# A change to a kernel

A Trainium2 kernel in Tile. Each change is traced through the code before it is run; then its result is given, and at the end why.

## The inputs

From the reference program:

~~~python
D_MODEL = 2048
BATCH = 1
SEQ = 256
DEPTH = 2
HEAD_DIM = 128
REL_HEADS = 8
A_HEADS = REL_HEADS
A_KV_HEADS = 2
A_WINDOW = 128
B_HEADS = 8
C_HEADS = REL_HEADS
C_KV_GROUPS = 2
CMP_BLOCK = 32
CMP_STRIDE = 16
CMP_HIDDEN = 256
SEL_BLOCK = 64
N_SELECT = 8
C_WINDOW = 512
D_HEADS = 8
D_CONV = 4
GDN_CHUNK = 64
NUM_BUCKETS = 32
MAX_DISTANCE = 128
D_FF = 11 * D_MODEL // 4
FFN_CONV = 3
Q_BLOCK = 128
EPS = 1e-6
NEG_INF = -1e30
FORCE_SCORE = 1e9
SCALE = HEAD_DIM ** -0.5
EVEN_WIDTH = (A_HEADS + B_HEADS) * HEAD_DIM
ODD_WIDTH = (C_HEADS + D_HEADS) * HEAD_DIM
EVEN_SPLITS = (A_HEADS * HEAD_DIM, A_KV_HEADS * HEAD_DIM, A_KV_HEADS * HEAD_DIM,
               B_HEADS * HEAD_DIM, B_HEADS * HEAD_DIM, B_HEADS * HEAD_DIM, B_HEADS)
ODD_SPLITS = ((C_HEADS * HEAD_DIM,) + (C_KV_GROUPS * HEAD_DIM,) * 6 + (3 * C_HEADS,)
              + (D_HEADS * HEAD_DIM,) * 3 + (D_HEADS, D_HEADS, D_HEADS * HEAD_DIM))
EVEN_COLS = sum(EVEN_SPLITS)
ODD_COLS = sum(ODD_SPLITS)
~~~

The reference program's inputs, by name, type and shape:

~~~text
x: float32 [1, 256, 2048]
rel_bias: float32 [32, 8]
norm_mix: float32 [2, 2048]
norm_ffn: float32 [2, 2048]
norm_final: float32 [2048]
ev_w_in: float32 [1, 2048, 4616]
ev_b_forget: float32 [1, 8]
ev_sinks: float32 [1, 8]
ev_w_out: float32 [1, 2048, 2048]
od_w_in: float32 [1, 2048, 6696]
od_cmp_pos: float32 [1, 2, 32, 128]
od_cmp_w1: float32 [1, 2, 4096, 256]
od_cmp_w2: float32 [1, 2, 256, 128]
od_conv_w: float32 [1, 4, 3072]
od_a_log: float32 [1, 8]
od_dt_bias: float32 [1, 8]
od_gdn_norm: float32 [1, 128]
od_w_out: float32 [1, 2048, 2048]
ffn_w_up: float32 [2, 2048, 11264]
ffn_conv_w: float32 [2, 3, 5632]
ffn_conv_b: float32 [2, 5632]
ffn_w_down: float32 [2, 5632, 2048]
~~~

## The kernel

This version passes the check below. Parts that the changes do not touch are left out, as marked.

~~~python
from contextlib import ExitStack
import numpy as np
import concourse.bass as bass
import concourse.tile as tile
from concourse import mybir
from concourse._compat import with_exitstack
F32 = mybir.dt.float32
F32R = mybir.dt.float32r
I32 = mybir.dt.int32
AF = mybir.ActivationFunctionType
ALU = mybir.AluOpType
PSUM = bass.MemoryType.PSUM
DRAM = bass.MemoryType.DRAM
T = 256
DM = 2048
KT = 16
DFF = 5632
HT = DFF // 128
HH = HT // 2
SCALE = 128 ** -0.5
EPS = 1e-6
NEG = -1e30
DEPTH = 2
NW = 3
PF = (1,)
WI = 2
YR = 4
S1 = 2
S2 = 4
FO = 4
WF = 1
C1 = 2
C2 = 1
C3 = 3
C4 = 1
WC = 1
WN = 2
WQ = 3
FR = 4
FF = 2
W0 = 5
WP = 2
WE = 4
WT = 4
WS = 3
def _t5_bucket(dist):
    n = np.maximum(dist, 0)
    lr = np.log(np.maximum(n, 1).astype(np.float32) / np.float32(16)) / np.float32(np.log(128 / 16))
    large = np.minimum(16 + (lr * np.float32(16)).astype(np.int32), 31)
    return np.where(n < 16, n, large)
def _pack(parts):
    off, cols, o = {}, [], 0
    for name, a in parts:
        b = np.zeros((128, a.shape[1]), np.float32)
        b[:a.shape[0]] = a
        cols.append(b)
        off[name] = (o, a.shape[1])
        o += a.shape[1]
    return np.ascontiguousarray(np.concatenate(cols, 1)), off
def _consts():
# ... lines 61 to 76 left out
    pj = p % 64
    blk = (p[:, None] // 64) == (p[None, :] // 64)
    lv, lvt = [], []
    for s in (1, 2, 4, 8, 16, 32):
        a, b = pj[:, None], i64[None, :]
        same = (a // (2 * s)) == (b // (2 * s))
        lv.append((same & (a % (2 * s) < s) & (b % (2 * s) >= s)).astype(f))
        lvt.append((same & (a % (2 * s) >= s) & (b % (2 * s) < s)).astype(f))
    q = (np.arange(2)[:, None] * 128 + p[None, :])
    c = np.arange(16)
    cm = np.where((16 * c[None, None, :] + 31 <= q[:, :, None]) & (c < 15)[None, None, :], 0.0, NEG)
    c2, o2 = _pack([
# ... lines 89 to 92 left out
        ("cmask", np.concatenate([cm[0], cm[1]], 1).astype(f)),
        ("bones", blk.astype(f)),
        ("lt", np.concatenate([-lvt[0]] + lvt[1:], 1)),
    ])
    c3, o3 = _pack([
        ("btri", (blk & (p[:, None] <= p[None, :])).astype(f)),
        ("half", np.stack([p < 64, p >= 64], 1).astype(f)),
        ("swap", ((p[:, None] + 64) % 128 == p[None, :]).astype(f)),
# ... lines 101 to 104 left out
_VEC = {}
# ... lines 106 to 110 left out
def trunk(ctx, tc, a, out):
    nc = tc.nc
    V, A, G, P = nc.vector, nc.scalar, nc.gpsimd, nc.tensor
    ctx.enter_context(tc.manual_schedule())
    keep = ctx.enter_context(tc.tile_pool(name="keep", bufs=1))
    tmp = ctx.enter_context(tc.tile_pool(name="tmp", bufs=2))
    psm = ctx.enter_context(tc.tile_pool(name="psm", bufs=3, space=PSUM))
    pss = ctx.enter_context(tc.tile_pool(name="pss", bufs=1, space=PSUM))
    dram = ctx.enter_context(tc.tile_pool(name="dram", bufs=1, space=DRAM))
    def big(tag, shape, dt=F32, name=None):
        return keep.tile(shape, dt, tag=tag, name=name or tag)
    def bank(tag):
        return pss.tile([128, 512], F32, tag=tag, name=tag)
    loads, pieces, sides = [], [], []
    state = {"fr": FR, "nl": 0, "ns": 0, "i": 0}
    wf_tiles, sp_tiles = {}, {}
    def issue_load(l):
        src, n = loads[l]
        t = tmp.tile([128, 2048], F32, tag="wf", name="wf", bufs=3)
        nc.sync.dma_start(t[:, :n], src)
        wf_tiles[l] = t
    def split(i):
        pc = pieces[i]
        t = wf_tiles[pc["load"]]
        w = t[:, pc["off"]:pc["off"] + pc["n"]]
        if pc["native"]:
            sp_tiles[i] = (w, None)
            return
        wh = tmp.tile([128, 1024], F32R, tag="wh", name="wh", bufs=NW)
        wl = tmp.tile([128, 1024], F32R, tag="wl", name="wl", bufs=NW)
        n = pc["n"]
        fr = pc["fr"]
        m = n // fr
        def part(c, e):
            A.copy(wh[:, c], w[:, c])
            e.tensor_tensor(wl[:, c], w[:, c], wh[:, c].bitcast(F32), op=ALU.subtract)
        for q in range(fr):
            frags.append(lambda c=slice(q * m, q * m + m if q < fr - 1 else n),
                         e=G if i > 12 and fr == 4 and q in PF else V: part(c, e))
        sp_tiles[i] = (wh, wl)
    frags = []
    def settle():
        while frags:
            frags.pop(0)()
    def step_sides():
        for s in list(sides):
            s[1] -= 1
            if s[1] > 0 or (s[2] is not None and not s[2]()):
                continue
            advance(s)
    def advance(s):
        try:
            r = next(s[0])
        except StopIteration:
            sides.remove(s)
            s[3] = True
            return
        s[2] = r if callable(r) else None
        s[1] = 0 if callable(r) else r
    def side(gen, now=False):
        s = [gen, 0, None, False]
        if now:
            sides.insert(0, s)
            advance(s)
        else:
            sides.append(s)
        return s
    ready = {}
    def start(fn, ps, key):
        g = fn(ps)
        if g is not None:
            s = side(g, True)
            if key is not None:
                ready[key] = s
    def need(key):
        s = ready.pop(key, None)
        if s is not None:
            drain(s)
    def drain(s):
        while not s[3]:
            if s[2] is not None:
                assert s[2]()
            advance(s)
    pending = []
    norm = {"ready": True}
    def flush():
        if pending and norm["ready"]:
            pending.pop(0)()
    def room(n):
        while len(pending) > n:
            if norm["ready"]:
                flush()
            else:
                step_sides()
    def run():
        while state["i"] < len(pieces):
            i = state["i"]
            while state["ns"] < len(pieces) and state["ns"] < i + NW:
                l = pieces[state["ns"]]["load"]
                while state["nl"] < len(loads) and state["nl"] <= l + 2:
                    issue_load(state["nl"])
                    state["nl"] += 1
                split(state["ns"])
                state["ns"] += 1
            if i < 2:
                settle()
            pc = pieces[i]
            if pc["pre"]:
                pc["pre"]()
            wh, wl = sp_tiles.pop(i)
            pc["mm"](wh, wl)
            settle()
            if pc["after"]:
                pending.append(pc["after"])
                flush()
            state["i"] += 1
    def add_piece(load, off, n, mm, after=None, pre=None, native=False):
        pieces.append(dict(load=load, off=off, n=n, mm=mm, after=after, pre=pre, native=native, fr=state["fr"]))
    def hook():
        if frags:
            frags.pop(0)()
        step_sides()
        flush()
    def f_job(src, nk, rhs, evac, pre=None, key=None, tag=None, one=False):
        box = {}
        k0 = 0
        first = True
        while k0 < nk:
            lk = min(16, nk - k0)
            loads.append((src[:, k0:k0 + lk, :].rearrange("p k c -> p (k c)"), lk * 128))
            l = len(loads) - 1
            o = 0
            while o < lk:
                n = min(8, lk - o)
                kk = k0 + o
                def mm(wh, wl, kk=kk, n=n):
                    if kk == 0:
                        if not tag:
                            room(2)
                        box["ps"] = bank(tag) if tag else psm.tile([128, 512], F32, tag="mm", name="mm")
                    ps = box["ps"]
                    for q in range(n):
                        k = kk + q
                        xb = rhs(k)
                        c = slice(q * 128, (q + 1) * 128)
                        if one:
                            P.matmul(ps[:, 0:256], wh[:, c], xb[:, 0, :], start=k == 0, stop=False)
                            P.matmul(ps[:, 0:256], wh[:, c], xb[:, 1, :], start=False, stop=False)
                            P.matmul(ps[:, 0:256], wl[:, c], xb[:, 0, :], start=False, stop=k == nk - 1)
                        else:
                            P.matmul(ps, wh[:, c], xb.rearrange("p a t -> p (a t)"), start=k == 0, stop=False)
                            P.matmul(ps[:, 256:512], wl[:, c], xb[:, 0, :], start=False, stop=k == nk - 1)
                        if q % 2 or q == n - 1:
                            hook()
                last = k0 + o + n == nk
                add_piece(l, o * 128, n * 128, mm, (lambda: start(evac, box["ps"], key)) if last else None,
                          pre if first else None)
                first = False
                o += n
            k0 += lk
    def v_job(src, ncol, xs, evac, pre=None):
        box = {}
        per = 1024 // ncol
        k0 = 0
        while k0 < KT:
            lk = min(2 * per, KT - k0)
            loads.append((src[:, k0:k0 + lk, :].rearrange("p k c -> p (k c)"), lk * ncol))
            l = len(loads) - 1
            o = 0
            while o < lk:
                n = min(per, lk - o)
                kk = k0 + o
                def mm(wh, wl, kk=kk, n=n):
                    if kk == 0:
                        room(1)
                        box["ps"] = [psm.tile([128, 512], F32, tag="mm", name="mm") for _ in range(2)]
                    for q in range(n):
                        k = kk + q
                        c = slice(q * ncol, (q + 1) * ncol)
                        for b in range(2):
                            ps = box["ps"][b][:, :ncol]
                            xh = xs(k)[:, 0, b * 128:(b + 1) * 128]
                            xl = xs(k)[:, 1, b * 128:(b + 1) * 128]
                            P.matmul(ps, xh, wh[:, c], start=k == 0, stop=False)
                            P.matmul(ps, xl, wh[:, c], start=False, stop=False)
                            P.matmul(ps, xh, wl[:, c], start=False, stop=k == KT - 1)
                    hook()
                last = kk + n == KT
                add_piece(l, o * ncol, n * ncol, mm, (lambda: evac(box["ps"])) if last else None,
                          pre if kk == 0 else None)
                o += n
            k0 += lk
    def load_c(src, pack, tag, parts=128):
        t = big(tag, [128, pack.shape[1]], name=tag)
        nc.sync.dma_start(t, src)
        return t
    ident = c0 = big("c0", [128, 128])
    vec = big("vec", [128, _o])
    ones = big("ones", [128, 128])
    hT = big("hT", [128, KT, T])
    G.memset(ones, 1.0)
    nv = _VEC["g"][1]
    nc.scalar.dma_start(vec[:, :nv], a["vec"][:, :nv])
    A.activation(tmp.tile([128, 2], F32, tag="nv", name="warm")[:, :1], ones[:, :1], AF.Square)
    row = big("row", [128, 32])
    nc.scalar.dma_start(row, bass.AP(tensor=a["row"].tensor, offset=a["row"].offset, ap=[[0, 128], [1, 32]]))
    def vc(name, i, w=1):
        o = _VEC[name][0] + i
        return vec[:, o:o + w]
    def cs(t, pack, name, i=0, w=None, rows=128):
        o, n = pack[1][name]
        return t[:rows, o + i:o + i + (w or n)]
    xhl = big("xhl", [128, KT, 2, T], F32R)
    acc = {}
    def split_x(k, gi):
        g = vc("g", gi * 16 + k)
        A.activation(xhl[:, k, 0], hT[:, k], AF.Copy, scale=g)
        V.scalar_tensor_tensor(xhl[:, k, 1], hT[:, k], g, xhl[:, k, 0].bitcast(F32), op0=ALU.mult, op1=ALU.subtract)
    def squares(k):
        h = hT[:, k]
        if k == 0:
            acc["t"] = tmp.tile([128, T], F32, tag="acc", name="acc", bufs=1)
            A.activation(acc["t"], h, AF.Square)
        else:
            q = tmp.tile([128, T], F32, tag="sq", name="sq", bufs=1)
            A.activation(q, h, AF.Square)
            gadd(acc["t"], acc["t"], q)
        acc["n"] = k + 1
    def gmul(out, x, y):
        G.tensor_tensor(out, x, y, op=ALU.mult)
    def gadd(out, x, y):
        G.tensor_tensor(out, x, y, op=ALU.add)
    def rsqrt(y, v, n, it=3):
        t = tmp.tile([128, 16], F32, tag="rs", name="rs", bufs=2)[:, :n]
        V.tensor_scalar(t.bitcast(I32), v.bitcast(I32), 1, None, op0=ALU.logical_shift_right)
        V.tensor_scalar(y.bitcast(I32), t.bitcast(I32), -1.0, float(0x5f3759df), op0=ALU.mult, op1=ALU.add)
        for _ in range(it):
            yield
            V.scalar_tensor_tensor(t, y, -0.5, y, op0=ALU.mult, op1=ALU.mult)
            V.tensor_tensor(t, t, v, op=ALU.mult)
            V.scalar_tensor_tensor(y, t, 1.5, y, op0=ALU.add, op1=ALU.mult)
    def rsqrt_now(*x):
        for _ in rsqrt(*x):
            pass
    R = {}
    def norm_gen(scaled=False, w=4):
        yield lambda: acc.get("n") == KT
        yield w
        acc["n"] = 0
        ps = bank("s4")
        for b in range(2):
            P.matmul(ps[:, b:b + 1], acc["t"][:, b * 128:(b + 1) * 128], ones[:, 0:1], start=True, stop=True)
        v = tmp.tile([128, 2], F32, tag="nv", name="nv")
        col = tmp.tile([128, 2], F32, tag="rcol", name="rcol")
        V.tensor_scalar(v, ps[:, 0:2], 1.0 / DM, EPS, op0=ALU.mult, op1=ALU.add)
        rsqrt_now(col, v, 2)
        yield 2 * w
        ps = bank("s4")
        for b in range(2):
            P.transpose(ps[:, b * 128:(b + 1) * 128], col[:, b:b + 1].to_broadcast([128, 128]), ident)
        bc = tmp.tile([128, T], F32, tag="rbc", name="rbc", bufs=1)
        A.copy(bc, ps[:, :T])
        R["col"], R["bc"] = col, bc
        if scaled:
            bs = tmp.tile([128, T], F32, tag="rbs", name="rbs", bufs=1)
            A.activation(bs, ps[:, :T], AF.Copy, scale=SCALE)
            R["bs"] = bs
        norm["ready"] = True
    def fsum(ps):
        tb = tmp.tile([128, T], F32, tag="tb", name="tb", bufs=2)
        A.copy(tb, ps[:, T:2 * T])
        yield WF
        t = tmp.tile([128, T], F32, tag="ta", name="ta", bufs=2)
        V.tensor_tensor(t, ps[:, :T], tb, op=ALU.add)
        return t
    def to_res(k, gi, scaled):
        def ev(ps):
            t = yield from fsum(ps)
            e = V if k > 12 else G
            if scaled:
                e.tensor_tensor(t, t, R["bc"], op=ALU.mult)
            e.tensor_tensor(hT[:, k], hT[:, k], t, op=ALU.add)
            if gi == "none":
                return
            y = YR if k < 12 else 2
            yield 4 if scaled else y
            if gi is not None:
                split_x(k, gi)
                yield y
            squares(k)
        return ev
    fin = {}
    def to_out(k):
        g = vc("g", 64 + k)
        def ev(ps):
            if k == 0:
                fin["o"] = big("t16_1", [128, KT, T], name="o")
            o = fin["o"][:, k]
            if k == KT - 1:
                fin["ps"] = fps = bank("s4")
                for b in range(2):
                    P.matmul(fps[:, b:b + 1], acc["t"][:, b * 128:(b + 1) * 128], ones[:, 0:1], start=b == 0, stop=False)
                t = tmp.tile([128, T], F32, tag="ta", name="ta", bufs=2)
                V.tensor_tensor(t, ps[:, :T], R["bc"], op=ALU.mult)
                V.tensor_tensor(t, t, hT[:, k], op=ALU.add)
                q = tmp.tile([128, T], F32, tag="sq", name="sq", bufs=1)
                V.tensor_tensor(q, t, t, op=ALU.mult)
# ... lines 418 to 420 left out
            t = yield from fsum(ps)
            gmul(t, t, R["bc"])
            gadd(hT[:, k], hT[:, k], t)
            yield 3
            squares(k)
            A.activation(o, hT[:, k], AF.Copy, scale=g)
        return ev
    def xk(k):
        need(("x", k))
        return xhl[:, k]
    def hsplit(dst_h, dst_l, ps, eng=None):
        A.copy(dst_h, ps)
        (eng or V).tensor_tensor(dst_l, ps, dst_h.bitcast(F32), op=ALU.subtract)
    def softplus(x, n, name):
        t = [tmp.tile([128, n], F32, tag=f"sp{q}", name=f"sp{q}", bufs=1) for q in range(5)]
        na, e, s, s2, p = t
        V.tensor_scalar(na, x, -1.0, None, op0=ALU.mult)
        V.tensor_tensor(na, na, x, op=ALU.min)
        A.activation(e, na, AF.Exp)
        V.tensor_scalar(s2, e, 2.0, None, op0=ALU.add)
# ... lines 441 to 445 left out
            V.scalar_tensor_tensor(p, p, 1.0 / m, s2, op0=ALU.add, op1=ALU.mult)
        V.scalar_tensor_tensor(p, p, 1.0, s, op0=ALU.add, op1=ALU.mult)
        V.tensor_scalar(e, x, 0.0, None, op0=ALU.max)
        res = tmp.tile([128, n], F32, tag=name, name=name, bufs=1)
        V.scalar_tensor_tensor(res, p, 2.0, e, op0=ALU.mult, op1=ALU.add)
        return res
    cb = big("t16_1", [128, _CB[0].shape[1]], name="cb")
    nc.scalar.dma_start(cb[:32], a["cb"][:32])
    rb = tmp.tile([32, 8], F32, tag="rb", name="rb", bufs=1)
    nc.scalar.dma_start(rb, a["rel_bias"])
    scr = [dram.tile([8, 384], F32, name=f"scr{q}") for q in range(2)]
    def bias_gen():
        yield 6
        ps = bank("s0")
        P.matmul(ps[:8, :384], rb, cs(cb, _CB, "onehot", rows=32), start=True, stop=True)
        brow = []
        for q, m in enumerate(("mask_a", "mask_c")):
            brow.append(tmp.tile([8, 384], F32, tag=f"E{q}", name="brow", bufs=1))
            V.tensor_tensor(brow[q], ps[:8, :384], cs(cb, _CB, m, rows=8), op=ALU.add)
        for q in range(2):
            yield 4
            nc.scalar.dma_start(scr[q], brow[q])
        yield 16
        state["bias"] = True
    def load_bias(q, h, tag):
        t = tmp.tile([128, T], F32, tag=tag, name="bias", bufs=1)
        r = scr[q]
        nc.scalar.dma_start(t, bass.AP(tensor=r.tensor, offset=r.offset + h * 384 + 1, ap=[[1, 128], [1, T]]))
        return t
    def last_keys(t, n):
        return bass.AP(tensor=t.tensor, offset=t.offset + n - 1, ap=[t.ap[0], [-1, n]])
    def small(tag, n, bufs=1):
        return tmp.tile([128, n], F32, tag=tag, name=tag, bufs=bufs)
    def head_gen(h, tags, u, q, k, v, add1, add0, oT, extra=None, sink=None):
        S = bank(tags[0])
        last = extra is None
        P.matmul(S[:, 0:T], q[:, 128:256], k, start=True, stop=last)
        if extra:
            el, er = extra
            P.matmul(S[:, 0:T], el[:, 128:256], er, start=False, stop=True)
        P.matmul(S[:, T:384], q[:, 0:128], k[:, 0:128], start=True, stop=last)
        if extra:
            P.matmul(S[:, T:384], el[:, 0:128], er[:, 0:128], start=False, stop=True)
        yield 2
        E = tmp.tile([128, 512], F32, tag=f"E{u}", name="E", bufs=1)
        mx, nm, sm = (small(f"{n}{u}", 2, 1) for n in ("mx", "nm", "sm"))
        V.tensor_tensor_reduce(E[:, 0:T], S[:, 0:T], add1, 1.0, -3e38, ALU.add, ALU.max, mx[:, 0:1])
        V.tensor_tensor_reduce(E[:, T:384], S[:, T:384], add0, 1.0, -3e38, ALU.add, ALU.max, mx[:, 1:2])
        if sink is not None:
            V.tensor_scalar(nm, mx, sink, -1.0, op0=ALU.max, op1=ALU.mult)
        else:
# ... lines 497 to 499 left out
        A.activation(E[:, T:384], E[:, T:384], AF.Exp, bias=nm[:, 1:2], accum_out=sm[:, 1:2])
        if sink is not None:
            es = small(f"es{u}", 2, 1)
            A.activation(es, nm, AF.Exp, bias=sink)
        yield 2
        if sink is not None:
            V.tensor_add(sm, sm, es)
        V.reciprocal(sm, sm)
# ... lines 508 to 514 left out
        PT = tmp.tile([128, 512], F32, tag=f"PT{u}", name="PT", bufs=1)
        A.copy(PT[:, :384], pt[:, :384])
        yield 4
        po = bank(tags[0])
# ... lines 519 to 522 left out
    def even_mixer():
# ... lines 524 to 541 left out
        lsd = tmp.tile([128, 2, 40], F32, tag="lsd", name="lsd", bufs=1)
        G.memset(lsd, 0.0)
        crow = tmp.tile([40, T], F32, tag="cT0", name="crow", bufs=1)
        def c_gen():
# ... lines 546 to 557 left out
            done["c"] = True
        def ev_q(h):
            def ev(ps):
                t = yield from fsum(ps)
                gmul(qa[:, h], t, R["bs"])
                done["qa"] += 1
            return ev
        def ev_k(g):
            def ev(ps):
                t = yield from fsum(ps)
                gmul(ka[:, g], t, R["bc"])
            return ev
        def ev_vaf(ps):
            for b in range(2):
                A.activation(va[:, b], ps[b][:, :256], AF.Copy, scale=R["col"][:, b:b + 1])
                V.scalar_tensor_tensor(fx[:, b * 8:b * 8 + 8], ps[b][:, 256:264], R["col"][:, b:b + 1], bf,
                                       op0=ALU.mult, op1=ALU.add)
            done["va"] = 1
            side(c_gen())
        def ev_vb(n):
            def ev(ps):
                for b in range(2):
                    A.activation(vb[:, b, n * 512:(n + 1) * 512], ps[b], AF.Copy, scale=R["col"][:, b:b + 1])
                done["vb"] += 1
            return ev
        qk = {}
        def ev_qkb(h, j):
            def ev(ps):
                t = yield from fsum(ps)
                if j == 0:
                    qk[h] = tmp.tile([128, 2, T], F32, tag=f"n{h % 4}", name="qkb", bufs=1)
                gmul(qk[h][:, j], t, R["bs"] if j == 0 else R["bc"])
                done["qb"] += j
            return ev
        def a_gen():
            for h in range(8):
                yield lambda: done["qa"] > h and done["va"] and state.get("bias")
                if h == 0:
                    nxt = load_bias(0, 0, "bias0")
# ... lines 597 to 604 left out
        def ep(h):
            G.tensor_copy(el[h % 2][0:8], ident[0:8, h:h + 1].to_broadcast([8, T]))
            V.tensor_scalar(el[h % 2][32:40], crow[32:40], ident[32:40, 32 + h:33 + h], None, op0=ALU.mult)
        def b_gen():
            nonlocal oB
            for h in range(8):
                yield lambda: done["qb"] > h and done["c"]
                if h == 0:
                    oB = big("t16_1", [128, 8, 2, T], F32R, name="oB")
                    ep(0)
                if h < 7:
                    ep(h + 1)
                yield WQ
                e = el[h % 2]
                yield from head_gen(h, ("s2", "s3"), 1, qk[h][:, 0], qk[h][:, 1],
                                    lambda b: vb[:, b, h * 128:(h + 1) * 128],
                                    causal, causal[:, 128:], oB[:, h], extra=(e, er))
        x = xk
        wF, wV0, wV1 = a["w_evF"], a["w_evV0"], a["w_evV1"]
        blk = iter(range(26))
        for g in range(2):
            f_job(wF[next(blk)], 16, x, ev_k(g))
        for h in range(8):
            f_job(wF[next(blk)], 16, x, ev_q(h), tag={1: "s2", 2: "s3"}.get(h))
            if h == 2:
                v_job(wV0, 264, x, ev_vaf)
        ag = side(a_gen())
        for n in range(2):
            v_job(wV1[n], 512, x, ev_vb(n))
        for h in range(8):
            for j in range(2):
                f_job(wF[next(blk)], 16, x, ev_qkb(h, j))
        bg = side(b_gen())
        wo = a["w_evO"]
        for n in range(16):
            f_job(wo[n, :, 0:8], 8, lambda k: oA[:, k], to_res(n, "none", False),
                  pre=(lambda: drain(ag)) if n == 0 else None)
        state["fr"] = FO
        for n in range(16):
            f_job(wo[n, :, 8:16], 8, lambda k: oB[:, k], to_res(n, 2, False), key=("x", n),
                  pre=(lambda: drain(bg)) if n == 0 else None)
    def ffn(l, gi_next):
        wu, wd = a[f"w_up{l}"], a[f"w_dn{l}"]
        state["fr"] = FF
        def hid(half):
            ts = [big("t8_0", [128, 4, 2, T], F32R, name="hid0"), big("t8_1", [128, 4, 2, T], F32R, name="hid1"),
                  big("t8_2", [128, 4, 2, T], F32R, name="hid2"), big("t16_0", [128, 8, 2, T], F32R, name="hid3"),
                  big("t4", [128, 2, 2, T], F32R, name="hid4")]
            return [t[:, q] for t in ts for q in range(t.shape[1])]
        for half in range(2):
            box = {}
            for jj in range(HH):
                j = half * HH + jj
                def ev_u(ps, jj=jj, half=half, box=box):
                    if jj == 0:
                        box["h"] = hid(half)
                    tb = tmp.tile([128, T], F32, tag="tb", name="tb", bufs=2)
                    A.copy(tb, ps[:, T:2 * T])
                    u = tmp.tile([128, T], F32, tag=f"n{jj % 2}", name="u", bufs=1)
                    V.tensor_tensor(u, ps[:, :T], tb, op=ALU.add)
                    box["u"] = u
                def ev_g(ps, jj=jj, j=j, box=box, half=half):
                    u = box["u"]
                    t = yield from fsum(ps)
                    gp = tmp.tile([128, T + 4], F32, tag=f"E{j % 2}", name="gp", bufs=1)
                    G.memset(gp[:, 0:2], 0.0)
                    gmul(gp[:, 2:T + 2], t, R["bc"])
                    yield 4
                    cw = lambda i: vc("fcw", (l * 3 + i) * HT + j)
                    c = tmp.tile([128, T], F32, tag=f"PT{j % 2}", name="cv", bufs=1)
                    A.activation(c, gp[:, 2:T + 2], AF.Identity, scale=cw(2), bias=vc("fcb", l * HT + j))
                    V.scalar_tensor_tensor(c, gp[:, 1:T + 1], cw(1), c, op0=ALU.mult, op1=ALU.add)
                    V.scalar_tensor_tensor(c, gp[:, 0:T], cw(0), c, op0=ALU.mult, op1=ALU.add)
                    yield 2
                    A.activation(c, c, AF.Silu)
                    gmul(u, u, c)
                    yield 2
                    d = box["h"][jj]
                    hsplit(d[:, 0], d[:, 1], u)
                f_job(wu[2 * j], 16, xk, ev_u)
                f_job(wu[2 * j + 1], 16, xk, ev_g, key=("hid", half, jj))
            def hk(k, half=half, box=box):
                need(("hid", half, k))
                return box["h"][k]
            for n in range(16):
                if half and gi_next is None:
                    f_job(wd[half, n], HH, hk, to_out(n), one=n == KT - 1)
                else:
                    f_job(wd[half, n], HH, hk,
                          to_res(n, gi_next if half else "none", True), key=("x", n) if half else None)
    def start_norm(scaled=False):
        def f():
            norm["ready"] = False
            side(norm_gen(scaled))
        return f
    def last_after(fn):
        pc = pieces[-1]
        prev = pc["after"]
        def f():
            prev()
            fn()
        pc["after"] = f
    def odd_mixer():
        state["fr"] = FR
        c2 = c3 = qc = ksw = vsw = oC = gba = gsb = kc = vcc = sc = w2 = hid = ngh = gd_v = None
        done = {"qc": 0, "cmp": False, "tok": False, "nsa": 0, "xpe": 0}
        inv_done, scan_done, v_done, carry, cnt, oD, xpe = {}, {}, {}, {}, {}, {}, {}
        v4 = lambda t: t.rearrange("p (a b) -> p a b", a=4)
        def setup():
# ... lines 714 to 722 left out
            hid = big("chid", [128, 2, 2, 32])
            kvs = big("t8_2", [128, 2048], name="kvs")
            ksw = kvs[:, 0:1024].rearrange("p (g s t) -> p g s t", g=2, s=2)
            vsw = kvs[:, 1024:2048].rearrange("p (b s c) -> p b s c", b=2, s=2)
# ... lines 727 to 741 left out
            for q in range(2):
                r = rg[:, q * 2048:q * 2048 + 2048]
                for n, o, w in (("Kt", 0, 512), ("bV", 512, 512), ("X", 1536, 256), ("AT", 1792, 256)):
                    gd_v.setdefault(n, []).append(v4(r[:, o:o + w]))
                gd_v.setdefault("vT", []).append(v42(r[:, 1024:1536]))
        k2 = lambda n, i=0, w=None: cs(c2, _C2, n, i, w)
        k3 = lambda n, i=0, w=None: cs(c3, _C3, n, i, w)
        def tok_gen():
# ... lines 750 to 761 left out
            bg = tmp.tile([128, 2, 2, 8], F32, tag="bg", name="bg", bufs=1)
# ... lines 763 to 768 left out
            bx = tmp.tile([128, 2, 2, 8], F32, tag="bx", name="bx", bufs=1)
            V.tensor_copy(bx.rearrange("p b s h -> p (b s h)"), ps[:, :32])
            gp = tmp.tile([128, 4, 4], F32, tag="gpl", name="gpl", bufs=1)
# ... lines 772 to 793 left out
        def ev_v0(ps):
            for b in range(2):
                A.activation(vsw[:, b, 0], ps[b][:, :256], AF.Copy, scale=R["col"][:, b:b + 1])
                V.tensor_scalar(gba[:, b], ps[b][:, 256:296], R["col"][:, b:b + 1], None, op0=ALU.mult)
            side(tok_gen())
        def ev_v1(ps):
            for b in range(2):
                A.activation(vsw[:, b, 1], ps[b][:, :256], AF.Copy, scale=R["col"][:, b:b + 1])
        def ev_cmp(j, g):
            def ev(ps):
                t = yield from fsum(ps)
                tk = tmp.tile([128, T], F32, tag=f"E{g}", name="kcm", bufs=1)
                gmul(tk, t, R["bc"])
                yield 2
                if g == 0:
                    xpe[j] = [tmp.tile([128, 16, 2, 16], F32, tag=f"n{2 * j + q}", name="xpe", bufs=1)
# ... lines 810 to 818 left out
        def cmp_piece(j, q, box={}):
            loads.append((a["cw1"][j, :, q * 8:q * 8 + 8, :].rearrange("p k c -> p (k c)"), 2048))
            def mm(w, _):
                if q == 0:
                    wait_for(lambda: done["xpe"] >= 2 * j + 2)
                box["ps"] = psm.tile([128, 512], F32, tag="mm", name="mm")
                for r in range(2):
                    for g in range(4):
                        p = q * 8 + r * 4 + g
                        P.matmul(box["ps"][g * 32:g * 32 + 32, 0:256],
                                 xpe[j][p // 16][:, p % 16].rearrange("p g c -> p (g c)"),
                                 w[:, (r * 4 + g) * 256:(r * 4 + g + 1) * 256],
                                 start=r == 0, stop=r == 1, tile_position=(0, g * 32))
                hook()
            def after():
                if q == 0:
                    xpe[j, "s"] = tmp.tile([128, T], F32, tag=f"bias{j}", name="cpa", bufs=1)
                    A.copy(xpe[j, "s"], box["ps"][:, 0:256])
                else:
                    V.tensor_tensor(xpe[j, "s"], box["ps"][:, 0:256], xpe[j, "s"], op=ALU.add)
                if q == 3:
                    side(cmp_gen(xpe[j, "s"], j))
# ... lines 841 to 867 left out
        def nsa_gen(u, tag, tE, tP, tC, tB):
# ... lines 869 to 872 left out
            while heads:
# ... lines 874 to 880 left out
                CT = big(tC, [16, T], name="cT") if tC[0] == "g" else tmp.tile([16, T], F32, tag=tC, name="cT", bufs=1)
                yield 2
                for qb in range(2):
                    q = qc[:, h, qb * 128:qb * 128 + 128]
                    n = 128 * (qb + 1)
                    S = bank(tag)
# ... lines 887 to 897 left out
                    E = tmp.tile([128, 512], F32, tag=tE, name="En", bufs=1)
# ... lines 899 to 921 left out
                    PT = tmp.tile([128, 512], F32, tag=tP, name="PTn", bufs=1)
# ... lines 923 to 936 left out
        def ev_conv(h, s):
            p, hh = divmod(h, 2)
            def ev(ps):
                if hh == 0 and s == 2:
                    wait_for(lambda: p < 2 or v_done.get(p - 2))
                return conv(ps)
            def conv(ps):
                kq, vT = gd_v["kq"][p], gd_v["vT"][p % 2]
                t = yield from fsum(ps)
                gp = tmp.tile([128, T + 4], F32, tag=("E0", "E1", "n2")[s], name="gp", bufs=1)
# ... lines 947 to 950 left out
                c = tmp.tile([128, T], F32, tag=("PT0", "PT1", "n3")[s], name="cv", bufs=1)
# ... lines 952 to 964 left out
        def ev_z(h):
            p, hh = divmod(h, 2)
            def ev(ps):
                wait_for(lambda: scan_done.get(p) and (h or len(scan_done) == 4))
                if h == 0:
                    oD["t"] = big("t16_1", [128, 8, 2, T], F32R, name="oD")
                return zz(ps)
            def zz(ps):
                t = yield from fsum(ps)
                z = tmp.tile([128, T], F32, tag=f"E{1}", name="z", bufs=1)
                gmul(z, t, R["bc"])
                yield 2
                th = tmp.tile([128, T], F32, tag="sq", name="th", bufs=1)
# ... lines 978 to 990 left out
        def inv_gen(p, ta, tb):
            yield lambda: cnt.get(p, 0) == 6 and done["tok"] and (p < 2 or scan_done.get(p - 2))
            K, vT = gd_v["kq"][p], gd_v["vT"][p % 2]
            S_ = lambda n: sc[n][:, p]
# ... lines 995 to 1010 left out
            for w, t in enumerate((tk, tq)):
                for c in range(4):
                    sq = tmp.tile([128, 128], F32, tag="gsq", name="gsq", bufs=1)
# ... lines 1014 to 1027 left out
            rg = tmp.tile([128, 8, 64], F32, tag="gsq", name="grg", bufs=1)
# ... lines 1029 to 1036 left out
            D = big("g0", [128, 4, 64], name="gD")
# ... lines 1038 to 1048 left out
            M = big("g1", [128, 4, 64], name="gM")
            V.tensor_tensor(M, v4(pr[:, 256:512]), D, op=ALU.mult)
            gmul(M, M, bc4(k2("strict")))
            U = big("g2", [128, 4, 64], name="gU")
            AT = gd_v["AT"][p % 2]
# ... lines 1054 to 1057 left out
            X = gd_v["X"][p % 2]
# ... lines 1059 to 1062 left out
            def pairmm(ps, l, r):
                for c in range(4):
                    for e in range(2):
                        q = slice(e * 64, e * 64 + 64)
                        P.matmul(ps[q, c], l[q, c], r[q, c], start=True, stop=True)
            def part(t, h, s):
                if h is None:
                    return t.rearrange("p c (g s) -> p c g s", s=s)
                return t.rearrange("p c (g t s) -> p c g t s", t=2, s=s)[:, :, :, h]
# ... lines 1072 to 1075 left out
            L = big("g1", [128, 4, 64], name="gL")
            A.copy(L, v4(pl[:, 0:256]))
            lv = lambda i_: bc4(k2("lt", i_ * 64, 64))
            Ls = tmp.tile([128, 4, 64], F32, tag="gLs", name="gLs", bufs=1)
            gmul(Ls, L, lv(1))
            yield 2
            XT = big("g0", [128, 4, 64], name="gXT")
            V.tensor_tensor(XT, L, lv(0), op=ALU.mult)
            V.tensor_tensor(XT, XT, bc4(k2("id2")), op=ALU.add)
            for i_ in range(1, 6):
# ... lines 1086 to 1089 left out
                Y = big("g2", [128, 4, 64], name="gY")
                A.copy(Y, py)
                if i_ < 5:
                    Ls = tmp.tile([128, 4, 64], F32, tag="gLs", name="gLs", bufs=1)
# ... lines 1094 to 1104 left out
        def scan_gen(p, ta, tb):
            yield lambda: inv_done.get(p)
            K, Kt, bV, X, AT, sR, so = carry.pop(p)
            S_ = lambda n: sc[n][:, p]
            St = None
            ss = small("gss", 4, 1)
            O = gd_v["O"][p]
            yield 2
            for c in range(4):
                if c:
# ... lines 1115 to 1119 left out
                    Rr = tmp.tile([128, 128], F32, tag="gR", name="gR", bufs=1)
                    V.scalar_tensor_tensor(Rr, pq[:, 0:128], sR[:, c:c + 1], bV[:, c], op0=ALU.mult, op1=ALU.add)
                    qs = tmp.tile([128, 128], F32, tag="gqs", name="gqs", bufs=1)
# ... lines 1123 to 1130 left out
                vn = tmp.tile([128, 128], F32, tag="gvn", name="gvn", bufs=1)
                A.copy(vn, pv[:, 0:128])
                yield WS
                if c < 3:
# ... lines 1135 to 1138 left out
                    Sn = tmp.tile([128, 2, 128], F32, tag="gS", name="gS")
# ... lines 1140 to 1156 left out
                sqo = tmp.tile([128, 128], F32, tag="gqs", name="gsqo", bufs=1)
# ... lines 1158 to 1175 left out
            OT = O.rearrange("p a (b c) -> p a b c", b=2)
# ... lines 1177 to 1179 left out
        wF = a["w_odF"]
        def ev_kk(s, g):
            def ev(ps):
                t = yield from fsum(ps)
                gmul(ksw[:, g, s], t, R["bc"])
            return ev
        def ev_qc(h):
            def ev(ps):
                t = yield from fsum(ps)
                gmul(qc[:, h], t, R["bs"])
                done["qc"] += 1
            return ev
        def inv_chain():
            for p in range(4):
                yield from inv_gen(p, "s0", "s1")
        def scan_chain():
            for p in range(4):
                yield from scan_gen(p, "s2", "s3")
        heads = list(range(8))
        nsa = []
        def start_gdn():
            side(inv_chain())
            side(scan_chain())
        def start_nsa():
            nonlocal qc
            qc = big("t8_1", [128, 8, T], name="qc")
            for q in ((0, "s0", "n0", "n2", "g0", "bias0"), (1, "s1", "n1", "n3", "g1", "bias1"),
                      (2, "s2", "E0", "PT0", "g2", "gLs")):
                nsa.append(side(nsa_gen(*q)))
        def wait_for(c):
            while not c():
                step_sides()
        def f_next(n, ev, **kw):
            f_job(wF[n], 16, x, ev, **kw)
        kcmp, vcmp, ksel, kwin, qcb, qkv, zb = 0, 2, 4, 6, 8, 16, 40
        for h in range(8):
# ... lines 1216 to 1233 left out
        f_next(qcb + 7, ev_qc(7))
        wo = a["w_odO"]
        def od(k):
            need(("z", k))
            return oD["t"][:, k]
        for n in range(16):
            f_job(wo[n, :, 8:16], 8, od, to_res(n, "none", False))
        state["fr"] = FO
        for n in range(16):
            f_job(wo[n, :, 0:8], 8, lambda k: oC[:, k], to_res(n, 3, False), key=("x", n),
                  pre=(lambda: wait_for(lambda: done["nsa"] == 8)) if n == 0 else None)
    late = [(c0, a["c0"]), (vec[:, nv:], a["vec"][:, nv:])]
    sqs = [big("t8_0", [128, 8, T], name="sqs"), big("t8_1", [128, 8, T], name="sqs")]
    def first_gen():
        f = lambda t: t.rearrange("p a t -> p (a t)")
        s = [f(sqs[q // 2][:, 4 * (q % 2):4 * (q % 2) + 4]) for q in range(4)]
        for q in range(4):
            h = f(hT[:, 4 * q:4 * q + 4])
            if q % 2:
                V.tensor_mul(s[q], h, h)
            else:
                A.activation(s[q], h, AF.Square)
            if q % 2:
                G.tensor_tensor(s[q - 1], s[q - 1], s[q], op=ALU.add)
            yield S1
        yield S2
        V.tensor_add(s[0], s[0], s[2])
        yield 2
        V.tensor_add(s[0][:, 0:512], s[0][:, 0:512], s[0][:, 512:1024])
        acc["t"] = tmp.tile([128, T], F32, tag="acc", name="acc", bufs=1)
        V.tensor_add(acc["t"], s[0][:, 0:256], s[0][:, 256:512])
        yield W0
        acc["n"] = KT
    def boot(gi):
        src, n = loads[0]
        wf_tiles[0] = t = tmp.tile([128, 2048], F32, tag="wf", name="wf", bufs=3)
        state["nl"] = 1
        h = n // 2
        def lx(q):
            nc.sync.dma_start(hT[:, 4 * q:4 * q + 4], a["x"][:, 4 * q:4 * q + 4])
        def sx(q):
            for k in range(4 * q, 4 * q + 4):
                split_x(k, gi)
        lx(0)
        nc.sync.dma_start(t[:, :h], src[:, :h])
        lx(1)
        lx(2)
        nc.sync.dma_start(t[:, h:n], src[:, h:n])
        lx(3)
        issue_load(1)
        state["nl"] = 2
        for d, s in late:
            nc.sync.dma_start(d, s)
        sx(0)
        split(0)
        settle()
        sx(1)
        sx(2)
        split(1)
        settle()
        sx(3)
        state["ns"] = 2
    side(first_gen())
    side(bias_gen())
    start_norm(True)()
    even_mixer()
    last_after(start_norm())
    ffn(0, 1)
    last_after(start_norm(True))
    odd_mixer()
    last_after(start_norm())
    ffn(1, None)
    boot(0)
    run()
    fps = fin["ps"]
    for b in range(2):
        P.matmul(fps[:, b:b + 1], fin["sq"][:, b * 128:(b + 1) * 128], ones[:, 0:1], start=False, stop=b == 1)
    v = tmp.tile([128, 2], F32, tag="nv", name="nv")
    col = tmp.tile([128, 2], F32, tag="rcol", name="rcol")
# ... lines 1313 to 1317 left out
    bs = tmp.tile([128, T], F32, tag="rbc", name="bs", bufs=1)
    A.copy(bs, bc)
    o = fin["o"]
    wide = lambda t, n: t[:, None, :].to_broadcast([128, n, T])
    for q, (k, n) in enumerate(((0, 1), (1, 3), (4, 4), (8, 5))):
        V.tensor_tensor(o[:, k:k + n], o[:, k:k + n], wide(bc, n), op=ALU.mult)
        (nc.scalar, nc.sync)[q % 2].dma_start(out[:, k:k + n], o[:, k:k + n])
        if q == 0:
            gmul(o[:, 13:16], o[:, 13:16], wide(bs, 3))
        if q == 2:
            nc.scalar.dma_start(out[:, 13:16], o[:, 13:16])
def _fblk(w):
    k, n = w.shape
    return np.ascontiguousarray(w.reshape(k // 128, 128, n // 128, 128).transpose(2, 1, 0, 3))
def _vblk(w):
    k, n = w.shape
    return np.ascontiguousarray(w.reshape(k // 128, 128, n).transpose(1, 0, 2))
def _layout(i):
    f = lambda n: np.asarray(i[n])
    d = {}
    d["x"] = np.ascontiguousarray(f("x")[0].T.reshape(KT, 128, T).transpose(1, 0, 2))
    d["c0"], d["c1"], d["cb"], d["c2"] = _C0[0], _C1[0], _CB[0], _C2[0]
    d["c3"] = _C3[0]
# ... lines 1341 to 1348 left out
    w = f("ev_w_in")[0]
    qa, ka, va, qb, kb, vb, fg = np.split(w, np.cumsum((1024, 256, 256, 1024, 1024, 1024))[:6], axis=1)
    qk = np.stack([qb.reshape(DM, 8, 128), kb.reshape(DM, 8, 128)], 2).reshape(DM, 2048)
    d["w_evF"] = _fblk(np.concatenate([ka, qa, qk], 1))
# ... lines 1353 to 1355 left out
    w = f("od_w_in")[0]
    (qc, kcmp, vcmp, ksel, vsel, kwin, vwin, gates, qd, kd, vd, beta, al, z) = np.split(
        w, np.cumsum((1024,) + (256,) * 6 + (24,) + (1024,) * 3 + (8, 8)), axis=1)
    qkv = np.stack([m.reshape(DM, 8, 128) for m in (qd, kd, vd)], 2).reshape(DM, 3072)
# ... lines 1360 to 1371 left out
def _build(arrays):
    import concourse.bacc as _bacc
    nc = _bacc.Bacc("TRN2", target_bir_lowering=False, num_devices=1)
    aps = {n: nc.dram_tensor(f"in_{n}_dram", v.shape, mybir.dt.from_np(v.dtype), kind="ExternalInput").ap()
           for n, v in arrays.items()}
    out = nc.dram_tensor("out_0_dram", (128, KT, T), F32, kind="ExternalOutput").ap()
    with tile.TileContext(nc) as tc:
        trunk(tc, aps, out)
    return nc
def kernel(**inputs):
    from concourse.bass_utils import run_bass_kernel_spmd as _run
    arrays = _layout(inputs)
    nc = _build(arrays)
    r = _run(nc, [{f"in_{n}_dram": v for n, v in arrays.items()}], core_ids=[0])
    o = np.asarray(r.results[0]["out_0_dram"])
    return np.ascontiguousarray(o.transpose(1, 0, 2).reshape(DM, T).T)[None]
~~~

## The check

Each version is built for the chip and then run in the instruction-level simulator with its race detector on. The run must end, and the outputs must be finite and agree with the reference within bounds. A version can fail by a data race, a semaphore race, a deadlock, NaN or inf, wrong values, a read of memory that it has not written, or a refusal by the build. The simulator fills memory that was never written with NaN and refuses most reads of bytes that still belong to an earlier tile. Tile gives a tile its slot at its first write; tiles of one tag take their slots in the order in which the code first writes them, while other ready work may be reordered; a deadlock over slots is found when the kernel is built.

## Change 1, to the kernel above

~~~diff
--- before.py
+++ after.py
@@ -43,6 +43,7 @@
 WE = 4
 WT = 4
 WS = 3
+WARM = 9
 def _t5_bucket(dist):
     n = np.maximum(dist, 0)
     lr = np.log(np.maximum(n, 1).astype(np.float32) / np.float32(16)) / np.float32(np.log(128 / 16))
@@ -126,12 +127,27 @@
     wf_tiles, sp_tiles = {}, {}
     def issue_load(l):
         src, n = loads[l]
+        if callable(src):
+            wf_tiles[l] = src()
+            return
         t = tmp.tile([128, 2048], F32, tag="wf", name="wf", bufs=3)
         nc.sync.dma_start(t[:, :n], src)
         wf_tiles[l] = t
     def split(i):
         pc = pieces[i]
         t = wf_tiles[pc["load"]]
+        if "parts" in pc:
+            wh = tmp.tile([128, 1024], F32R, tag="wh", name="wh", bufs=NW)
+            wl = tmp.tile([128, 1024], F32R, tag="wl", name="wl", bufs=NW)
+            for k in pc["rows"]:
+                frags.append(lambda k=k: split_x(k, 0))
+            for o, c, n, e in pc["parts"]:
+                def piece(o=o, c=c, n=n, e=e):
+                    A.copy(wh[:, c:c + n], t[:, o:o + n])
+                    e.tensor_tensor(wl[:, c:c + n], t[:, o:o + n], wh[:, c:c + n].bitcast(F32), op=ALU.subtract)
+                frags.append(piece)
+            sp_tiles[i] = (wh, wl)
+            return
         w = t[:, pc["off"]:pc["off"] + pc["n"]]
         if pc["native"]:
             sp_tiles[i] = (w, None)
@@ -212,17 +228,16 @@
                     state["nl"] += 1
                 split(state["ns"])
                 state["ns"] += 1
-            if i < 2:
-                settle()
             pc = pieces[i]
             if pc["pre"]:
                 pc["pre"]()
             wh, wl = sp_tiles.pop(i)
             pc["mm"](wh, wl)
             settle()
-            if pc["after"]:
-                pending.append(pc["after"])
-                flush()
+            for fn in pc["after"] if isinstance(pc["after"], list) else [pc["after"]]:
+                if fn:
+                    pending.append(fn)
+                    flush()
             state["i"] += 1
     def add_piece(load, off, n, mm, after=None, pre=None, native=False):
         pieces.append(dict(load=load, off=off, n=n, mm=mm, after=after, pre=pre, native=native, fr=state["fr"]))
@@ -300,6 +315,29 @@
                           pre if kk == 0 else None)
                 o += n
             k0 += lk
+    def boot_job(src, evacs, rhs, bring):
+        box = {}
+        nb = len(evacs)
+        for c in range(4):
+            loads.append((lambda c=c: bring(c), nb * 512))
+            for q in range(2):
+                def mm(wh, wl, c=c, q=q):
+                    if c == q == 0:
+                        box["ps"] = [psm.tile([128, 512], F32, tag="mm", name="mm") for _ in range(nb)]
+                    for j in range(nb):
+                        ps = box["ps"][j]
+                        for r in range(2):
+                            k = 4 * c + 2 * q + r
+                            w = slice((2 * j + r) * 128, (2 * j + r + 1) * 128)
+                            xb = rhs(k)
+                            P.matmul(ps, wh[:, w], xb.rearrange("p a t -> p (a t)"), start=k == 0, stop=False)
+                            P.matmul(ps[:, 256:512], wl[:, w], xb[:, 0, :], start=False, stop=k == KT - 1)
+                        hook()
+                last = c == 3 and q == 1
+                add_piece(len(loads) - 1, 0, nb * 256, mm,
+                          [lambda j=j: start(evacs[j], box["ps"][j], None) for j in range(nb)] if last else None)
+                pieces[-1]["rows"] = range(4 * c + 2 * q, 4 * c + 2 * q + 2)
+                pieces[-1]["parts"] = [(j * 512 + q * 256, j * 256, 256, G if j == 1 else V) for j in range(nb)]
     def load_c(src, pack, tag, parts=128):
         t = big(tag, [128, pack.shape[1]], name=tag)
         nc.sync.dma_start(t, src)
@@ -455,7 +493,7 @@
     nc.scalar.dma_start(rb, a["rel_bias"])
     scr = [dram.tile([8, 384], F32, name=f"scr{q}") for q in range(2)]
     def bias_gen():
-        yield 6
+        yield 34
         ps = bank("s0")
         P.matmul(ps[:8, :384], rb, cs(cb, _CB, "onehot", rows=32), start=True, stop=True)
         brow = []
@@ -621,10 +659,9 @@
                                     causal, causal[:, 128:], oB[:, h], extra=(e, er))
         x = xk
         wF, wV0, wV1 = a["w_evF"], a["w_evV0"], a["w_evV1"]
-        blk = iter(range(26))
-        for g in range(2):
-            f_job(wF[next(blk)], 16, x, ev_k(g))
-        for h in range(8):
+        blk = iter(range(3, 26))
+        boot_job(wF[0:3], [ev_k(0), ev_k(1), ev_q(0)], lambda k: xhl[:, k], lambda c: bring(c, wF))
+        for h in range(1, 8):
             f_job(wF[next(blk)], 16, x, ev_q(h), tag={1: "s2", 2: "s3"}.get(h))
             if h == 2:
                 v_job(wV0, 264, x, ev_vaf)
@@ -1247,51 +1284,48 @@
     def first_gen():
         f = lambda t: t.rearrange("p a t -> p (a t)")
         s = [f(sqs[q // 2][:, 4 * (q % 2):4 * (q % 2) + 4]) for q in range(4)]
+        yield 24
         for q in range(4):
             h = f(hT[:, 4 * q:4 * q + 4])
             if q % 2:
                 V.tensor_mul(s[q], h, h)
+                G.tensor_tensor(s[q - 1], s[q - 1], s[q], op=ALU.add)
             else:
                 A.activation(s[q], h, AF.Square)
-            if q % 2:
-                G.tensor_tensor(s[q - 1], s[q - 1], s[q], op=ALU.add)
-            yield S1
-        yield S2
+            yield 1
+        yield 3
         V.tensor_add(s[0], s[0], s[2])
-        yield 2
+        yield 1
         V.tensor_add(s[0][:, 0:512], s[0][:, 0:512], s[0][:, 512:1024])
         acc["t"] = tmp.tile([128, T], F32, tag="acc", name="acc", bufs=1)
         V.tensor_add(acc["t"], s[0][:, 0:256], s[0][:, 256:512])
-        yield W0
+        yield 2
         acc["n"] = KT
+    def bring(c, src):
+        if c < 3:
+            t = tmp.tile([128, 2048], F32, tag="wf", name="wf", bufs=3)
+        else:
+            t = big("t8_2", [128, 2048], name="wf3")
+        w = t[:, 0:1536].rearrange("p (j x) -> p j x", j=3)
+        for q in range(2) if c == 0 else (None,):
+            k, n = (4 * c, 4) if q is None else (2 * q, 2)
+            nc.sync.dma_start(hT[:, k:k + n], a["x"][:, k:k + n])
+            nc.sync.dma_start(w[:, :, (k % 4) * 128:(k % 4 + n) * 128],
+                              src[0:3, :, k:k + n, :].rearrange("j p k c -> p j (k c)"))
+        return t
     def boot(gi):
-        src, n = loads[0]
-        wf_tiles[0] = t = tmp.tile([128, 2048], F32, tag="wf", name="wf", bufs=3)
-        state["nl"] = 1
-        h = n // 2
-        def lx(q):
-            nc.sync.dma_start(hT[:, 4 * q:4 * q + 4], a["x"][:, 4 * q:4 * q + 4])
-        def sx(q):
-            for k in range(4 * q, 4 * q + 4):
-                split_x(k, gi)
-        lx(0)
-        nc.sync.dma_start(t[:, :h], src[:, :h])
-        lx(1)
-        lx(2)
-        nc.sync.dma_start(t[:, h:n], src[:, h:n])
-        lx(3)
-        issue_load(1)
-        state["nl"] = 2
+        dummy = bank("s4")
+        for _ in range(WARM):
+            P.matmul(dummy[:, 0:128], ones, ones, start=True, stop=True)
+        for c in range(4):
+            issue_load(c)
         for d, s in late:
             nc.sync.dma_start(d, s)
-        sx(0)
-        split(0)
-        settle()
-        sx(1)
-        sx(2)
-        split(1)
-        settle()
-        sx(3)
+        issue_load(4)
+        state["nl"] = 5
+        for i in range(2):
+            split(i)
+            settle()
         state["ns"] = 2
     side(first_gen())
     side(bias_gen())
~~~

### Trace

1. The diff, in order.
 - `WARM = 9`: a count.
 - `issue_load`: a callable source supplies the tile itself.
 - `split`: a "parts" branch puts two `split_x` rows and three 256-column splits into `frags`; tags wh, wl, buffer `xhl`.
 - `run`: `if i < 2: settle()` removed; "after" may be a list.
 - `boot_job`: 4 loads, 8 pieces, 3 psm banks, 3 hooks per piece.
 - `bias_gen`: first yield 6 becomes 34.
 - `even_mixer`: k0, k1 and q0 become one boot job.
 - `first_gen`: starts with `yield 24`, later yields shortened.
 - `bring`: tag wf, tag t8_2, `hT`.
 - `boot`: nine dummy matmuls in s4, then loads 0 to 4.

2. Index check. Part (j, q) copies `t[:, j*512+q*256 : +256]` to `wh[:, j*256 : +256]`. `bring(c)` places block j, row k at `j*512 + (k%4)*128`. For c=3, q=1, r=1, j=2: k=15, source column 1024+256+128=1408, wh column 640, and mm reads slice `(5)*128`=640. That agrees. The two half loads for c=0 fill 0:256 and 256:512 of each block. The source view "j p k c -> p j (k c)" is [128,3,n*128], the shape of the destination. Columns 1536 and up of wf are never read, nor are wh columns 768 and up.

3. Does the removed settle leave piece 0 or 1 unsplit? `boot` splits and settles both, which writes `xhl` rows 0 to 3. Piece 2 is split before mm(0) and settled after it, two iterations before its use. Rows 14 and 15 belong to piece 7, split at i=5. Every row is written before mm reads it.

4. Dummy matmuls: `ones` is memset earlier, the output is 128 fp32 columns in one bank, and nothing reads it. The next s4 tile is the norm's, with start=True on its matmuls. The operands are SBUF and the output PSUM, which is legal for TensorE.

5. wf slots: loads 0, 1, 2 take the three, and load 4's DMA is written before the readers of load 0. Does that block? The DMA waits on splits 0 and 1, which need only x, vec and load 0, all issued ahead of it. The sync queue has nothing behind it that those splits need. Load 5 is issued at i=4, when splits 2 and 3 are already traced. No cycle. wf3 in t8_2 is read by pieces 6 and 7. Whether a t8_2 tile is written earlier in `even_mixer` lies in left-out lines.

6. When does the norm become ready now? Sides include first_gen, bias_gen, norm_gen. Hook 1 starts first_gen, which yields 24. Hooks 25, 26, 27, 28 run q=0..3; hook 29 yields 3; hook 32 adds; hook 33 adds and yields 2; hook 35 sets `acc["n"]`=16. norm_gen passes its condition at hook 35 and yields 4; at hook 39 it does the statistic and yields 8; at hook 47 it sets `norm["ready"]`.

7. Hooks available: boot job 8*3=24; q1 (tag s2) 8, to 32; q2 (tag s3) 8, to 40. Tagged jobs skip `room(2)`. At hook 40 nothing has been flushed, so `pending` = k0, k1, q0, q1, q2, five entries. Then the v_job for `wV0` calls `room(1)`. It spins `step_sides()` seven times until ready, then runs `flush()` four times in a row, without a `step_sides()` between.

8. The old counts for comparison: first_gen set n at hook 20, the norm was ready at hook 32, and the eight hooks of q2 each did one `step_sides` and one `flush`. The evacuations came out one per hook. The burst of four is new.

9. What does the burst write? Each flush calls `start`, which calls `side(g, True)`: `sides.insert(0, s)` and `advance(s)`. The generator runs `fsum` as far as `yield WF` (WF=1): it writes a tb tile with `A.copy(tb, ...)`. So four tb tiles are first written: tb(k0), tb(k1), tb(q0), tb(q1). Tag tb has `bufs=2`. tb(q0) needs a slot from tb(k0) or tb(k1), and tb(q1) needs the other. Their only readers are the `V.tensor_tensor(t, ps[:, :T], tb, ...)` lines after the yield.

10. In what order are those readers written? Each insert goes to position 0, so the list is [q1, q0, k1, k0, ...]. At the next hook `step_sides` walks that order: the q1 add first, then q0, k1, k0. Each add is the first write of a ta tile, so the ta order is q1, q0, k1, k0.

11. Can reordering rescue it? Tiles of one tag are first written in code order. The chain:
 - add(q1), the first ta write, reads tb(q1).
 - tb(q1) comes after tb(q0), the third tb tile, which needs tb(k0) or tb(k1) released.
 - tb(k0) is released by add(k0), tb(k1) by add(k1).
 - Both adds write ta tiles that come after add(q1)'s.
 This is a closed cycle: add(q1) waits on tb(q1), tb(q1) on add(k0)/add(k1), and those on add(q1). It holds even if VectorE and ScalarE work may be shuffled otherwise. If engine order is kept, the same cycle stands on the VectorE queue, which the Trainium skill's PSUM page describes as strict FIFO.

12. Could another path drain k0 before q1 is started? `key` is None for all four, so `need` never touches them. `room` only flushes once ready. The ev_q and ev_k bodies are printed and use `fsum` directly. The unseen lines of `even_mixer` cannot alter `fsum`, `side` or the bufs. The psm banks also stay held by the stuck adds, so the v_job's first matmuls would wait too.

13. Remaining places. `bias_gen` at hook 35 uses s0 and cb, well before oB takes t16_1. sqs in t8_0 and t8_1 are written at hooks 25 to 28, before any evacuation. All depend on tracked tiles, and no unordered access appears.

14. Weighing: indices, loads and warm-up close. The one fault is the slot cycle on tb and ta at the burst of four evacuations before the `wV0` job. It follows on every schedule and would be found at build, ahead of any numerical effect. The forecast is a deadlock.

Verdict before the run: it deadlocks (chance of passing: 6 in 100).

### Result

The version deadlocked.

~~~text
DeadlockException: Deadlock detected!
Tile mm_519 (needed by I-521, InstMatmult from kernel.py::309) is waiting for a slot of tag 'mm' (without tag= or offset=, a tile's tag is its name) of pool 'psm' (bufs=3); all of that tag's slots are held by mm_161, mm_162, mm_163.
Tile tb_515 (needed by I-516, InstTensorCopy from kernel.py::419) is waiting for a slot of tag 'tb' (without tag= or offset=, a tile's tag is its name) of pool 'tmp' (bufs=2); all of that tag's slots are held by tb_511, tb_513.
Tile wf_592 (needed by I-593, InstDMACopy from kernel.py::134) is waiting for a slot of tag 'wf' (without tag= or offset=, a tile's tag is its name) of pool 'tmp' (bufs=3); all of that tag's slots are held by wf_354, wf_416, wf_499.
If the tiles on a line above must be live at the same time, raise bufs= for their tag or give some of them another tag.
  line 1418, in kernel: nc = _build(arrays)
  line 1412, in _build: with tile.TileContext(nc) as tc:
~~~

## Trying a fix

Steps 9 to 11 found it: tb_515 is q0's tb, tb_511 and tb_513 are k0's and k1's; mm_161 to mm_163 hold the boot job's three banks and mm_519 waits for them. A repair must let `room` call `step_sides()` between consecutive flushes.

~~~diff
--- before.py
+++ after.py
@@ -215,8 +215,6 @@
     def room(n):
         while len(pending) > n:
-            if norm["ready"]:
-                flush()
-            else:
-                step_sides()
+            step_sides()
+            flush()
     def run():
         while state["i"] < len(pieces):
~~~

`flush` itself tests `norm["ready"]`, so the wait still spins. Then the adds of k0, k1 and q0 are written before the next tb, two slots suffice, and the v_job's banks come free. Only q1's add is left for the next hook, and its bank is s2. A later `room` may advance sides one step sooner, and the deadlock may have hidden a fault in values or slots; both seem unlikely. Chance of passing: 85 in 100.

The patched version passed the check.

The run confirms the slot cycle and, with no other edit, that the delayed boot works; the patched version was not run on a chip. The patch cures the fault for the check and keeps the whole change. It gives up the run of copies ahead of their adds. "A repair must let `room` call `step_sides()`" is too strong: more `tb` buffers could break the cycle too. The back-to-back flushes over the list in `run()` remain, safe while the norm is not ready there.

## Why change 1 failed

The deciding rule is the check's: tiles of one tag are first written in code order, so `sides.insert(0, s)` fixes a reversed `ta` order that no reordering undoes. `room` was no safer before the change. Readiness at hook 32 protected it: k0 was flushed in that hook, k1 by `run()` after it, and two copies before any add fit `bufs=2`.

On a chip. The build stops while the instructions are being ordered, so no program exists and nothing reaches a chip.

The trace in hindsight. Steps 7, 9, 10 and 11 decided it and hold. Step 8 is false in "The evacuations came out one per hook": in the first kernel k0 starts at hook 32, and `run()` then flushes k1 before hook 33. Step 12's remark that the psm banks stay held is borne out by the message. The failing result names neither the fourth wf tile of `boot` from step 5 nor the s4 tile; its waiting wf tile is a later one, likely a consequence of the stall. Steps 5 and 13 rested partly on left-out lines of `even_mixer` for the t8 tags. The patched version leaves those tiles and `first_gen` as they were and passed, so the check finds no fault in them.

To carry over. When a change moves the condition that releases queued evacuations, or queues more of them before it, count how many start back to back before any second half is traced, and compare that with `bufs` of the tile each leaves live. Check too whether inserting at the front of the list reverses the order in which the releasing instructions are traced. More starts than slots close a cycle only where a release of an early tile is held behind one that needs a later tile, as here; adds traced in the order of the starts would free the slots one by one.
